# A change to a kernel

A Trainium2 kernel in raw Bass. Each change is traced through the code before it is run; then its result is given, and at the end why.

## The inputs

From the reference program:

~~~python
D_MODEL = 1024
BATCH = 1
SEQ = 1024
DEPTH = 1
CONV_DIM = D_MODEL
CONV_KERNEL = 31
POOL_DIM = D_MODEL
POOL_WINDOWS = (2, 4, 8, 16)
N_POOL_GROUPS = len(POOL_WINDOWS)
POOL_GROUP_DIM = POOL_DIM // N_POOL_GROUPS
POOL_OUT_GROUP_DIM = D_MODEL // N_POOL_GROUPS
D_FF = 2816
FFN_KERNEL = 3
IN_COLS = 2 * CONV_DIM + POOL_DIM + 2 * D_MODEL
EPS = 1e-6
kernel_name = "hybrid_gated_conformer_pool_block"
_drawn_inputs = setup_inputs
def setup_inputs(seed: int = 0) -> dict:
    key = jax.random.key(seed)
    ks = jax.random.split(key, 20)
    f32 = jnp.float32
    nrm = lambda k, shape: jax.random.normal(k, shape, f32)
    L, D = DEPTH, D_MODEL
    return {
        "x": nrm(ks[0], (BATCH, SEQ, D)),
        "w_in": nrm(ks[1], (L, D, IN_COLS)) * D ** -0.5,
        "b_in": nrm(ks[2], (L, IN_COLS)) * 0.02,
        "conv_dw_w": nrm(ks[3], (L, CONV_KERNEL, CONV_DIM)) * CONV_KERNEL ** -0.5,
        "conv_dw_b": nrm(ks[4], (L, CONV_DIM)) * 0.02,
        "conv_ln_g": 1.0 + 0.05 * nrm(ks[5], (L, CONV_DIM)),
        "conv_ln_b": 0.02 * nrm(ks[6], (L, CONV_DIM)),
        "conv_w_out": nrm(ks[7], (L, CONV_DIM, D)) * CONV_DIM ** -0.5,
        "pool_w": nrm(ks[8], (L, N_POOL_GROUPS, POOL_GROUP_DIM, POOL_OUT_GROUP_DIM)) * POOL_GROUP_DIM ** -0.5,
        "pool_scale": 1.0 + 0.05 * nrm(ks[9], (L, D)),
        "mix_w_out": nrm(ks[10], (L, D, D)) * D ** -0.5,
        "norm_mix": 1.0 + 0.05 * nrm(ks[11], (L, D)),
        "ffn_w_up": nrm(ks[12], (L, D, 2 * D_FF)) * D ** -0.5,
        "ffn_dw_w": nrm(ks[13], (L, FFN_KERNEL, 2 * D_FF)) * FFN_KERNEL ** -0.5,
        "ffn_dw_b": nrm(ks[14], (L, 2 * D_FF)) * 0.02,
        "ffn_w_down": nrm(ks[15], (L, D_FF, D)) * D_FF ** -0.5,
        "norm_ffn": 1.0 + 0.05 * nrm(ks[16], (L, D)),
        "norm_final": 1.0 + 0.05 * nrm(ks[17], (D,)),
    }
def setup_inputs(seed=0):
    import zlib
    import numpy as np
    out = dict(_drawn_inputs(seed))
    spreads = {}
    factors = {'b_in': 6.445,
     'conv_dw_b': 4.413,
     'conv_ln_g': 2.858,
     'conv_ln_b': 8.0,
     'ffn_dw_b': 4.066,
     'pool_scale': 3.492,
     'norm_ffn': 2.711}
    for name, (base, spread) in spreads.items():
        noise = np.random.default_rng([zlib.crc32(name.encode()), seed]).standard_normal(out[name].shape)
        drawn = base * np.exp(spread * noise) if base else spread * noise
        out[name] = __import__('jax').numpy.asarray(drawn.astype(out[name].dtype))
    for name, factor in factors.items():
        out[name] = (out[name] * factor).astype(out[name].dtype)
    return out
~~~

## The kernel

This version passes the check below. Parts that the changes do not touch are left out, as marked.

~~~python
EPS = 1e-6
P = 128
SEQ = 1024
HALF = SEQ // 2
PARTS = 4
PART = SEQ // PARTS
DM = 1024
KT = DM // P
TAPS = 31
PHASE = (TAPS + 1) // 2
PAD = PHASE - 1
WINDOWS = (2, 4, 8, 16)
NG = len(WINDOWS)
# ... lines 14 to 16 left out
CH = 8 * P
PLAIN = 2
BLOCK = 4 * HALF
# ... lines 20 to 29 left out
PAIR0 = 2
# ... lines 31 to 33 left out
CHUNK, TURN = {}, {}
# ... lines 35 to 39 left out
N_OUT = 5 * KT
# ... lines 41 to 44 left out
PRODUCTS = ("W11*B11", "S2*T2", "S1*T1", "S3*T3", "W12*B21", "W22*T4", "S4*B22")
NP7 = len(PRODUCTS)
P1, P6, P5, P7, P2, P4, P3 = range(NP7)
GP = KT - PAIR0
GATE_OPS = NP7 * GP
FIRST_GATE = CHUNK["a", PAIR0]
# ... lines 51 to 110 left out
def added_by(t):
    return sum(len(ADDED[q]) for q, _ in GROUPS[:t + 1])
# ... lines 113 to 115 left out
def sums_of(b):
    return sum({D6: 2, D5: 1, D7: 1}.get(q, 0) for q, _, _ in BLOCKS[:b + 1])
# ... lines 118 to 120 left out
LOADS = (
    "b0 b1 x0 u0 u1 even u2 u3 u4 u5 b2 b3 u6 u7 u8 u9 b4 u10 b5 b6 b7 x1 odd u11 u12 u13 u14 b8 u15 b9 u16 "
# ... lines 123 to 126 left out
BY_VECTOR = (
    "u8 u9 u10 a0 a1 u11 u12 u13 w8 u14 u15 w9 u16 u17 w10 a2 a3 w11 u18 u19 u20 u21 u22 u23 a4 w12 w13 a5 w14 "
    "a6 w15 a7 a8 w16 a9 a10 w17 w18 a11 w19 a12 w20 w21 w22 w23 a13 a14 u24 u25 u26 u27 u28 u29 w24 w25 w26 "
    "w27 w28 w29 w30 u30 u31 w31 u32 u33 w32 u34 u35 w33 w34 w35 a15 w36 w37 w38 a16 w39 w40 w41 a17 w42 u36 "
# ... lines 131 to 138 stand in the diff
    from contextlib import ExitStack
    f32, f32r = mybir.dt.float32, mybir.dt.float32r
    ACT = mybir.ActivationFunctionType
    ALU = mybir.AluOpType
# ... lines 143 to 148 left out
    with ctx:
# ... lines 150 to 157 left out
        def sems(*names):
            return [sem(n) for n in names]
        TS = KT * SEQ
        hi_f, h_hi = two_views("hi_f", "h_hi", TS)
        lo_f, h_lo = two_views("lo_f", "h_lo", TS)
        res, res_r = two_views("res", "res_r", TS)
        cv, cv_r = two_views("cv", "cv_r", TS)
        ga, ga_r = two_views("ga", "ga_r", TS)
        raw = sb("raw", 2 * CH)
        w_hi, w_lo = sb("w_hi", 2 * CH, f32r), sb("w_lo", 2 * CH, f32r)
        GLW = 2 * (PAD + HALF)
# ... lines 169 to 176 left out
        def slot(n, a=0, b=SEQ):
            return ps[:, n * SEQ + a:n * SEQ + b]
# ... lines 179 to 202 left out
        sq = [tmp[:, i * GLW:i * GLW + SEQ] for i in range(2)]
        def sq2(t):
            return sq[1][:, t % 2 * HALF:(t % 2 + 1) * HALF]
        def up_kept(t, s):
            return t[:, 6 * SEQ + s * CH:6 * SEQ + (s + 1) * CH]
        NORM2_AT = {KT + 1: (0, 1, 2), KT + 2: (3, 4), KT + 3: (5, 6), KT + 4: (7,)}
        raw_ffn = [tmp[:, 0:BLOCK], res[:, 0:BLOCK]]
        raw_down = [tmp[:, 0:BLOCK], tmp[:, BLOCK:2 * BLOCK], cv[:, 6 * SEQ:8 * SEQ], ga[:, 6 * SEQ:8 * SEQ], raw[:, 0:BLOCK]]
        w_sum = [tmp[:, 3 * SEQ + 64 + i * HALF:3 * SEQ + 64 + (i + 1) * HALF] for i in range(2)]
        acc_a = [raw[:, 0:SEQ], tile(res, 2), tile(res, 4)]
        acc_b = [raw[:, SEQ:2 * SEQ], tile(res, 3), tile(res, 5)]
        v1 = [res[:, 6 * SEQ + i * HALF:6 * SEQ + (i + 1) * HALF] for i in (1, 0)]
        u2, u3 = (res[:, 7 * SEQ + i * HALF:7 * SEQ + (i + 1) * HALF] for i in (1, 0))
        g_in = [tmp[:, (2 + i) * SEQ:(3 + i) * SEQ] for i in range(2)]
        def four(t, i, h=None):
# ... lines 218 to 226 stand in the diff
            return t[:, k * SEQ:(k + 2) * SEQ].rearrange("p (k n) -> p k n", k=2)[:, :, HALF:SEQ]
        def halves_of(t):
            return t.rearrange("p (k n) -> p k n", k=2)
        def gate_out(c, h):
            return tile(ga, c, *span(h)) if c == KT - 1 else second_half(hi_f, h)
# ... lines 232 to 237 left out
        gate_w = [raw[:, i * HALF:(i + 1) * HALF] for i in range(4)]
        def gate_op(w_t, n):
            return w_t[:, gate_slot(n) * HALF:(gate_slot(n) + 1) * HALF]
        def gate_bank(g, i):
            return bank(6 if (g, i) == (GP - 1, 2) else (0, 1, 7, 2, 3)[(3 * g + i) % 5])
# ... lines 243 to 251 stand in the diff
                return m_t[:, at:at + HALF]
            row, col = int(name[1]) - 1, int(name[2]) - 1
            return tile(h_t, 4 * row + k, *span(col))
# ... lines 255 to 258 left out
        U_HOME = ("B11", "T2", "T1", "T3", "B21", "B22")
        U_FREE = (P1, P6, P5, P7, P2, P3)
# ... lines 261 to 266 left out
        def u_tile(h_t, m_t, u):
            i, n = u % U_SLOTS, u_pieces(u)[1]
            name, k = U_HOME[i // 2], 2 * (i % 2)
            if name[0] == "T":
                at = (int(name[1]) - 1) * BLOCK + k * HALF
                return m_t[:, at:at + n * HALF].rearrange("p (k n) -> p k n", k=n)
            row, col = int(name[1]) - 1, int(name[2]) - 1
            at = (4 * row + k) * SEQ
# ... lines 275 to 287 left out
        def op_source(d):
            b, at = block_of(d)
# ... lines 290 to 292 left out
        POS_SUMS, POS_STD = 48, (0, 4, 8)
# ... lines 294 to 314 left out
        pw_hi = [ga_r[:, (4 + i) * SEQ:(4 + i) * SEQ + GW] for i in range(2)]
        pw_lo = [ga_r[:, (4 + i) * SEQ + GW:(4 + i) * SEQ + 2 * GW] for i in range(2)]
        gain_loaded, par_loaded, pw_loaded, out_stored = sems("gain_loaded", "par_loaded", "pw_loaded", "out_stored")
# ... lines 318 to 320 left out
        raw_loaded = [sem(f"raw_loaded{s}") for s in range(2)]
        split_go, w_hi_done, w_split, w_used = sems("split_go", "w_hi_done", "w_split", "w_used")
        consts, root_ready = sems("consts", "root_ready")
        inverted = sem("inverted")
        s1_half, s1_out, pool_mm = sems("s1_half", "s1_out", "pool_mm")
        var_done, std_done, bc_done = sems("var_done", "std_done", "bc_done")
        def norm(i, names):
            return {"nth": i + 1} | {n: sem(f"norm{i}_{n}") for n in names}
        n1 = [norm(p, ("val", "hi", "lo_v", "lo_p")) for p in range(NF)]
        pos_sum, third_half, val_half, first_glu = sems("pos_sum", "third_half", "val_half", "first_glu")
        pads, sums, pw_hi_done, pw_lo_done, p_mean, p_hi, p_lo = sems(
            "pads", "sums", "pw_hi_done", "pw_lo_done", "p_mean", "p_hi", "p_lo")
        gated = sem("gated")
        val_out, glu_done, conv_tap, conv_last, cv_done, cs_done, gb_done = sems(
# ... lines 335 to 341 stand in the diff
        n2 = [norm(NF + 1 + h, ("val", "hi", "lo_v", "lo_p")) for h in range(2)]
        x1_loaded = sem("x1_kept_most")
        x1_back = [sem(f"x1_back{i}") for i in range(MP)]
        x1_last = sem("x1_kept_last")
        t_sum, t_hi, t_lo = sems("t_sum", "t_hi", "t_lo")
        f_raw = [sem(f"f_raw{i}") for i in range(2)]
        f_sum, f_whi, f_wlo, f_used = sems("f_sum", "f_whi", "f_wlo", "f_used")
        f_v1, f_post = sems("f_v1", "f_post")
        f_acca, f_accb, f_ca1, f_ca, f_cb1, f_cb, f_gelu, f_g = sems(
# ... lines 351 to 355 left out
        g_t, g_hi, g_lo, d_sum, d_sum4, dn_ev = sems("g_t", "g_hi", "g_lo", "d_sum", "d_sum4", "dn_ev")
        half_sq, half_sum = sems("half_sq", "half_sum")
        x2_mm, x2_done, last_gain, last_scale, last_out = sems("x2_mm", "x2_done", "last_gain", "last_scale", "last_out")
        nf = [norm(NF + 3 + h, ("sq", "sum", "out")) for h in range(len(FINAL))]
        x1_kept = nc.dram_tensor("x1_kept", (KT * P, SEQ), f32, kind="Internal").ap()
        norm_dram, y_dram, a_dram = (nc.dram_tensor(n, (KT * P, w), f32, kind="Internal").ap().rearrange("(k p) n -> p k n", p=P)
# ... lines 362 to 364 left out
        def wait(eng, s, v):
            if not (isinstance(v, int) and v <= 0):
                eng.wait_ge(s, v)
# ... lines 368 to 370 left out
        def _(sp):
            x_s, x_d = res[:, :].rearrange("p (k n) -> p k n", k=KT), xT.rearrange("(k p) n -> p k n", p=P)
            x_p = x.rearrange("(k p) n -> p k n", p=P)
            def load_positions(k0, k1):
                sp.dma_start(x_pos[:, k0 * SEQ:k1 * SEQ].rearrange("p (k n) -> p k n", k=k1 - k0),
                             x_p[:, k0:k1, :]).then_inc(pos_loaded[k0], 16)
            def load_x(p, k0, k1):
                a, b = FIRST[p]
                sp.dma_start(x_s[:, k0:k1, a:b], x_d[:, k0:k1, a:b]).then_inc(x_loaded[p][k0], 16)
            def load_weights(n):
                s = n % 2
                sp.dma_start(raw[:, s * CH:(s + 1) * CH], wstream[n * P:(n + 1) * P, :]).then_inc(raw_loaded[s], 16)
# ... lines 383 to 400 left out
            def load_chunks(i0, i1):
                with sp.Fori(i0, i1) as i:
                    for s in range(2):
                        sp.wait_ge(w_split, 2 * i + s - 1)
                        sp.dma_start(raw[:, s * CH:(s + 1) * CH],
                                     wstream[bass.ds((2 * i + s) * P, P), :]).then_inc(raw_loaded[s], 16)
            def load_gates(g):
                for s in range(2):
                    if g == 0:
                        sp.wait_ge(w_split, FIRST_GATE - 1 + s)
                    elif s == 0:
                        sp.wait_ge(f_sum, 4 * g)
                        sp.wait_ge(f_wlo, NP7 * (g - 1) + P2 + 1)
                    else:
                        sp.wait_ge(f_wlo, NP7 * (g - 1) + P4 + 1)
                    load_weights(FIRST_GATE + 2 * g + s)
            def tiles(t, k0, k1):
                return t[:, k0 * SEQ:k1 * SEQ].rearrange("p (k n) -> p k n", k=k1 - k0)
            def keep_gate(c):
                sp.wait_ge(s1_out, gates_read(c - PAIR0, 4))
                sp.dma_start(halves_of(a_dram[:, c, :]), two_seconds(hi_f, 0)).then_inc(a_kept, 16)
            def keep_pooled(c):
# ... lines 423 to 468 stand in the diff
                sp.wait_ge(f_wlo, n)
                sp.dma_start(dst, wffn[b * P:(b + 1) * P, :]).then_inc(f_raw[b % 2], 16)
            g_d = g_dram.rearrange("(o i p) n -> p o i n", o=len(PIECES), p=P)
            def keep_even(i):
                sp.wait_ge(f_g, 2 * i + 1)
                wait(sp, e_kept[i % 2], 16 * (i // 2))
# ... lines 475 to 477 left out
            def keep_odd(i):
                sp.wait_ge(f_g, 2 * i + 2)
                wait(sp, o_kept[i % 2], 48 * (i // 2))
# ... lines 481 to 484 left out
            def load_u(u):
# ... lines 486 to 490 left out
                wait(sp, u_back[u % UNITS], 16 * (u // UNITS))
                sp.wait_ge(f_used, u_freed(u))
                sp.dma_start(u_raw(u), g_d[:, o, i:i + n, :]).then_inc(u_back[u % UNITS], 16)
            def load_block(b):
                q, m, c = BLOCKS[b]
                if b == 0:
                    sp.wait_ge(f_wlo, operand(FT - 1))
                elif b in (2, 3):
                    sp.wait_ge(f_used, operand(FT - 1, P4) + 1)
                else:
                    sp.wait_ge(f_wlo, FIRST_DOWN + ops_before_block(b))
# ... lines 502 to 510 left out
            def load_x1(m):
                if m == 0:
                    sp.wait_ge(f_wlo, FIRST_DOWN)
# ... lines 514 to 543 left out
            def store(f, k0, k1, done, n):
                a, b = FINAL[f]
                sp.wait_ge(done, n)
                sp.dma_start(o_d[:, k0:k1, a:b], x_s[:, k0:k1, a:b]).then_inc(out_stored, 16)
# ... lines 548 to 556 left out
        def _(pool):
# ... lines 558 to 564 left out
            def split(n, s, i):
                pool.wait_ge(raw_loaded[s], 16 * (i + 1))
                wait(pool, w_used, n - 3 if isinstance(n, int) and n < N_FIRST + 2 else n - 1)
                pool.sem_inc(split_go, 1)
                r, hi, lo = (t[:, s * CH:(s + 1) * CH] for t in (raw, w_hi, w_lo))
                pool.tensor_scalar(hi, r, 1.0, 0.0, ALU.mult, ALU.add).then_inc(w_hi_done, 1)
                pool.wait_ge(w_hi_done, n + 1)
                pool.tensor_tensor(lo, r, hi.bitcast(f32), ALU.subtract).then_inc(w_split, 1)
            def beside(what, i):
# ... lines 574 to 580 left out
                if what == "cs":
                    pool.wait_ge(cv_done, i + 1)
                    wait(pool, cs_done, i)
                    pool.tensor_tensor(csum, csum, tile(cv, i), ALU.add).then_inc(cs_done, 1)
                if what == "gb":
                    pool.wait_ge(s1_out, out_of(TURN["b", i]))
# ... lines 587 to 596 stand in the diff
                        pool.wait_ge(p_hi, 2 * i + j + 1)
                        pool.tensor_tensor(pp_lo[j], px[j][:, WPAD:], pp_hi[j].bitcast(f32), ALU.subtract).then_inc(p_lo, 1)
                if what == "w":
                    pool.wait_ge(pw_loaded, 16)
                    wait(pool, pool_mm, 2 * (i - 1))
# ... lines 602 to 605 left out
            def split_first(n):
                pool.wait_ge(raw_loaded[n % 2], 16 * (n // 2 + 1))
                r, (hi, lo) = raw[:, n % 2 * CH:(n % 2 + 1) * CH], first_w(n)
                pool.tensor_scalar(hi, r, 1.0, 0.0, ALU.mult, ALU.add).then_inc(w_hi_done, 1)
                pool.wait_ge(w_hi_done, n + 1)
                pool.tensor_tensor(lo, r, hi.bitcast(f32), ALU.subtract).then_inc(w_split, 1)
            def low_halves(z, a, b, bufs, ks=range(1, KT, 2)):
                for k in ks:
                    pool.wait_ge(z["hi"], k + 1)
# ... lines 615 to 620 left out
            for n in range(2, FIRST_GATE):
# ... lines 622 to 630 left out
            def gate_low(g, j, src):
                n = NP7 * g + j
                pool.wait_ge(f_whi, n + 1)
                pool.tensor_tensor(gate_op(w_lo, n), src, gate_op(w_hi, n).bitcast(f32), ALU.subtract).then_inc(f_wlo, 1)
# ... lines 635 to 648 stand in the diff
                gate_low(g, P5, s1)
                pool.wait_ge(f_sum, 4 * g + 3)
                gate_low(g, P7, w21)
                if g == 0:
                    beside("glu", KT - 1)
                gate_low(g, P2, w12)
                pool.wait_ge(f_wlo, NP7 * g + P5 + 1)
                pool.tensor_tensor(s1, s2, w12, ALU.add).then_inc(f_sum, 1)
                gate_low(g, P4, w22)
                pool.wait_ge(f_sum, 4 * g + 4)
                gate_low(g, P3, s1)
                if g == 1:
                    beside("cs", KT - 2)
            pool.sem_inc(w_split, 2 * GP)
            pool.sem_inc(w_hi_done, 2 * GP)
# ... lines 664 to 670 stand in the diff
            splits(N_OUT // 2 + 1, FIRST_LOW // 2)
            for n in range(FIRST_LOW, N_FFN):
                split(n, n % 2, n // 2)
                low_halves(n2[0], *span(0), None, (2 * (n - FIRST_LOW) + 1,))
            for n in range(N_FFN, N_FFN + 2):
                split(n, n % 2, n // 2)
            for n in range(N_FFN + 2, NCHUNKS):
                s = n % 2
                pool.wait_ge(raw_loaded[s], 16 * (n // 2 + 1))
                pool.wait_ge(w_used, N_FFN)
                hi, lo = up_kept(cv_r, s), up_kept(ga_r, s)
                pool.tensor_scalar(hi, raw[:, s * CH:(s + 1) * CH], 1.0, 0.0, ALU.mult, ALU.add).then_inc(w_hi_done, 1)
                pool.wait_ge(w_hi_done, n + 1)
                pool.tensor_tensor(lo, raw[:, s * CH:(s + 1) * CH], hi.bitcast(f32), ALU.subtract).then_inc(w_split, 1)
            low_halves(n2[1], *span(1), None)
            def w_low(n, src):
                pool.wait_ge(f_whi, n + 1)
                hi = ring_part(w_hi, h_hi, cv_r, ring_slot(n))
                lo = ring_part(w_lo, h_lo, ga_r, ring_slot(n))
                pool.tensor_tensor(lo, src, hi.bitcast(f32), ALU.subtract).then_inc(f_wlo, 1)
            def down_low(d):
                n, w = FIRST_DOWN + d, chunk_cols(OPS[d][2])
                pool.wait_ge(f_whi, n + 1)
                hi = ring_part(w_hi, h_hi, cv_r, ring_slot(n))[:, 0:w]
                lo = ring_part(w_lo, h_lo, ga_r, ring_slot(n))[:, 0:w]
                pool.tensor_tensor(lo, op_source(d), hi.bitcast(f32), ALU.subtract).then_inc(f_wlo, 1)
            def quarter(t, i):
                return t[:, i * HALF:(i + 1) * HALF]
            for p in range(PLAIN, FT):
                w, n, done = raw_ffn[p % 2], operand(p), 4 * (p - PLAIN + GP)
                w11, w12, w21, w22 = (quarter(w, i) for i in range(4))
# ... lines 702 to 705 left out
                else:
                    pool.wait_ge(f_wlo, n)
                pool.tensor_tensor(w_sum[0], w21, w22, ALU.add).then_inc(f_sum, 1)
                pool.wait_ge(f_sum, done + 1)
                if p == PLAIN:
                    pool.wait_ge(t_lo, 4 + 1)
                pool.tensor_tensor(w_sum[1], w_sum[0], w11, ALU.add).then_inc(f_sum, 1)
                if p == PLAIN:
                    pool.wait_ge(t_lo, 4 + 2)
                pool.tensor_tensor(w21, w11, w21, ALU.add).then_inc(f_sum, 1)
                w_low(n + P1, w11)
                pool.wait_ge(f_sum, done + 2)
                w_low(n + P6, w_sum[1])
                w_low(n + P5, w_sum[0])
                pool.wait_ge(f_sum, done + 3)
                w_low(n + P7, w21)
                w_low(n + P2, w12)
                pool.wait_ge(f_wlo, n + P2 + 1)
# ... lines 724 to 742 left out
        def _(act):
# ... lines 744 to 748 left out
            def square_sum(k):
                act.wait_ge(pos_loaded[k if k < 4 else k // 2 * 2], 16)
                x_k, at = x_pos[:, k * SEQ:(k + 1) * SEQ], POS_SUMS + k
# ... lines 752 to 759 left out
                act.activation(tile(h_hi, k, *FIRST[p]), n1_val(p, k), ACT.Copy).then_inc(n1[p]["hi"], 1)
# ... lines 761 to 780 left out
            def second_value(h):
                out = planes(tmp[:, GLW:2 * GLW])[:, :, PAD + h * PART:PAD + (h + 1) * PART]
                act.activation(out, apart(slot(3, *span(h))), ACT.Identity, bias=par1("b_in", 1)).then_inc(val_out if h else val_half, 1)
# ... lines 784 to 789 left out
            act.dma_start(norm_dram, res[:, :].rearrange("p (k n) -> p k n", k=KT)[:, :, HALF:SEQ]).then_inc(norm_kept, 16)
# ... lines 791 to 796 left out
            act.wait_ge(norm_kept, 16)
# ... lines 798 to 800 left out
            def read_out(turn, second, second_val, out_ap, func, **kw):
                for h in range(2):
                    act.wait_ge(*((s1_half, turn + 1) if h == 0 else (second, second_val)))
                    act.activation(out_ap[:, h * HALF:(h + 1) * HALF], slot(1, *span(h)), func, **kw).then_inc(s1_out, 1)
            def value(c, n):
                act.wait_ge(w_used, n + 1)
                wait(act, cv_done, c - 1)
                act.activation(glu_planes(c), apart(slot(0)), ACT.Identity, bias=par1("b_in", c)).then_inc(val_out, 1)
            def gate(c, turn, n):
                if c == 6:
                    act.wait_ge(p_lo, 2 * NG)
                for h in range(2):
                    act.wait_ge(*((s1_half, turn + 1) if h == 0 else (w_used, n + 1)))
                    act.activation(planes(tile(cv, c))[:, :, h * PART:(h + 1) * PART], apart(slot(1, *span(h))),
                                   ACT.Sigmoid, bias=par1("b_in", KT + c)).then_inc(s1_out, 1)
            def gate_a(c, turn, n):
                read_out(turn, w_used, n + 1, tile(ga, c), ACT.Sigmoid, bias=par1("b_in", 3 * KT + c))
            def gate_b(c, turn, n):
                wait(act, gb_done, c)
                if isinstance(c, int) and c == 0:
                    act.wait_ge(p_mean, 2 * NG)
                read_out(turn, w_used, n + 1, sgb, ACT.Sigmoid, bias=par1("b_in", 4 * KT + c))
            def pool_in(t, turn, n):
                wait(act, p_lo, 2 * (t // 2))
                read_out(turn, w_used, n + 1, px[t % 2][:, WPAD:], ACT.Identity, bias=par1("b_in", 2 * KT + t))
            def pool_hi(g):
                for j in range(2):
                    act.wait_ge(p_mean, 2 * g + j + 1)
                    wait(act, pool_mm, 2 * g)
                    act.activation(pp_hi[j], px[j][:, WPAD:], ACT.Copy).then_inc(p_hi, 1)
            def pool_out(g, turn):
                for m in range(2):
# ... lines 833 to 845 stand in the diff
                    act.wait_ge(raw_loaded[0], 16 * (FIRST_GATE // 2 + g + 1))
                s1, s2 = gate_sums(g)
                src, sums = ((gate_w[0], 0), (s2, 2), (s1, 1), (gate_w[2], 3), (gate_w[1], 0), (gate_w[3], 0), (s1, 4))[j]
                if sums:
                    act.wait_ge(f_sum, 4 * g + sums)
                if n < 4:
                    act.wait_ge(w_used, FIRST_GATE - 1 + n // 2)
                else:
                    act.wait_ge(f_used, gate_slot_free(n))
                act.activation(gate_op(w_hi, n), src, ACT.Copy).then_inc(f_whi, 1)
            handlers = {"g": gate, "a": gate_a, "b": gate_b, "p": pool_in}
            hi_after = {("p", 1): 0, ("m", 0): 1, ("m", 1): 2, ("m", 2): 3}
            for kind, i in START[3:]:
                if kind == "m":
                    pool_out(i, TURN[kind, i])
                elif kind == "v":
                    value(i, CHUNK[kind, i])
                else:
# ... lines 864 to 873 stand in the diff
                    gate_high(0, P6)
            def gate_first(g):
                act.wait_ge(f_used, NP7 * g + P1 + 1)
                if g >= 2:
                    act.wait_ge(f_post, gate_posted(g - 2, "c21"))
                act.activation(gate_v1[g % 2], gate_bank(g, 0), ACT.Copy).then_inc(f_v1, 1)
            def gate_a1(g):
                c = PAIR0 + g
                act.wait_ge(f_used, NP7 * g + P2 + 1)
                if PAIR0 < c < KT - 1:
                    act.wait_ge(a_kept, gates_kept(c - 1)[0])
                act.activation(gate_out(c, 0), gate_bank(g, 0), ACT.Sigmoid, bias=par1("b_in", 3 * KT + c)).then_inc(s1_out, 1)
            def gate_b_half(g, h):
                act.wait_ge(f_post, gate_posted(g, "c22" if h else "c21"))
                act.activation(sgb_half[h], sgb_half[h], ACT.Sigmoid, bias=par1("b_in", 4 * KT + PAIR0 + g)).then_inc(s1_out, 1)
            def gate_a2(g):
                act.wait_ge(f_post, gate_posted(g, "c12"))
                half = gate_out(PAIR0 + g, 1)
                act.activation(half, half, ACT.Sigmoid, bias=par1("b_in", 3 * KT + PAIR0 + g)).then_inc(s1_out, 1)
            def ln_squares(*cs):
                for c in cs:
                    act.wait_ge(ln["d"], c + 1)
                    wait(act, ln["sum"], c - 1)
                    act.activation(sq[c % 2], tile(cv, c), ACT.Square).then_inc(ln["sq"], 1)
            def ln_silu(*cs):
                for c in cs:
                    act.wait_ge(ln["n"], c + 1)
                    act.activation(tile(cv, c), tile(cv, c), ACT.Silu, bias=par1("ln_b", c), scale=par1("ln_g", c)).then_inc(ln["z"], 1)
            def z_high(h, *cs):
                for c in cs:
                    act.wait_ge(ln["z"], c + 1)
                    if h and c == 0:
                        act.wait_ge(a_kept, gates_kept(KT - 2)[0])
                        act.wait_ge(y_kept, gates_kept(KT - 2)[1])
                    used = (P1, P2, P2, P3)[2 * h + c // (KT // 2)]
                    act.wait_ge(f_used, GATE_OPS - NP7 + used + 1)
                    act.activation(tile(h_hi, c, *span(h)), together(tile(cv, c))[:, h * PART:(h + 1) * PART, :],
                                   ACT.Copy).then_inc(z_hi, 1)
# ... lines 912 to 997 left out
                act.activation(tile(h_hi, k, *span(h)), tile(res, k, *span(h)), ACT.Copy).then_inc(n2[h]["hi"], 1)
# ... lines 999 to 1008 left out
            def t_high(name, n_sum, src):
# ... lines 1010 to 1012 left out
                at = int(name[1]) - 1
# ... lines 1014 to 1043 left out
            def pair_high(p, j):
                w, done = raw_ffn[p % 2], 4 * (p - PLAIN + GP)
                if j == P1:
                    act.wait_ge(f_raw[p % 2], 16 * ((p - PLAIN) // 2 + 1))
                at, sums = {P1: (0, 0), P6: (None, 2), P5: (None, 1), P7: (2, 3), P2: (1, 0), P4: (3, 0), P3: (1, 4)}[j]
# ... lines 1049 to 1145 left out
                act.activation(nf_sq[j % 2] if j else nf_total[:, HALF:SEQ], tile(res, k, HALF, SEQ), ACT.Square).then_inc(nf[0]["sq"], 1)
# ... lines 1147 to 1160 left out
                act.activation(nf_sq[t % 2][:, 0:PART], tile(res, LAST_TILES[t % 2], *FINAL[f]), ACT.Square).then_inc(nf[f]["sq"], 1)
# ... lines 1162 to 1188 left out
        def _(dve):
# ... lines 1190 to 1246 left out
            def conv(c, between={}):
                base = c * (3 * PHASE - 1)
                if isinstance(c, int) and c == 0:
                    dve.wait_ge(first_glu, 5)
                else:
                    dve.wait_ge(glu_done, 2 * c)
                wait(dve, cv_done, c)
                acc_b, acc_e, acc_o = bank(4), bank(5), bank(6)
                n = 0
                for u in range(PHASE):
                    if u in between:
                        between[u]()
                    back = PHASE - 1 - u
                    sums = [(acc_b, glu_both(c, back), both_w[:, bass.ds(c * PHASE + u, 1)]),
                            (acc_e, glu(c, 0, back), par1("conv_w", c * TAPS + 2 * u))]
                    if back:
                        sums.append((acc_o, glu(c, 1, back - 1), par1("conv_w", c * TAPS + 2 * u + 1)))
                    for acc, x, w in sums:
                        if u == 0:
                            dve.tensor_scalar(acc, x, w, None, ALU.mult).then_inc(conv_tap, 1)
                        else:
                            dve.wait_ge(conv_tap, base + n - 2)
                            out = x if acc is acc_o and back == 1 else acc
                            dve.scalar_tensor_tensor(out=out, in0=x, scalar=w, in1=acc, op0=ALU.mult,
                                                     op1=ALU.add).then_inc(conv_tap, 1)
                        n += 1
                even, odd = (cv[:, bass.ds(c * SEQ + i * HALF, HALF)] for i in range(2))
                bias = par1("conv_b", c)
                dve.wait_ge(conv_tap, base + n)
                dve.tensor_tensor(odd, acc_b, glu(c, 1), ALU.subtract).then_inc(conv_last, 1)
                dve.scalar_tensor_tensor(out=even, in0=glu(c, 1, 1), scalar=bias, in1=acc_e, op0=ALU.add,
                                         op1=ALU.add).then_inc(conv_last, 1)
                dve.wait_ge(conv_last, 2 * c + 2)
                dve.scalar_tensor_tensor(out=odd, in0=odd, scalar=bias, in1=acc_e, op0=ALU.add,
                                         op1=ALU.subtract).then_inc(cv_done, 1)
# ... lines 1282 to 1299 left out
            conv(0)
            dve.wait_ge(norm_kept, 16)
            conv(1, {4: lambda: pool_mean(0)})
            for c in range(2, 5):
                pool_mean(c - 1)
                conv(c)
# ... lines 1306 to 1313 stand in the diff
                dve.wait_ge(f_v1, g + 1)
                dve.wait_ge(f_used, NP7 * g + P6 + 1)
                if PAIR0 < c < KT - 1:
                    dve.wait_ge(a_kept, gates_kept(c - 1)[0])
                dve.tensor_tensor(gate_out(c, 1), gate_v1[g % 2], gate_bank(g, 1), ALU.subtract).then_inc(f_post, 1)
            def gate_c22(g):
                dve.wait_ge(f_used, NP7 * g + P7 + 1)
                dve.wait_ge(gb_done, PAIR0 + g)
                if g == 0:
                    dve.wait_ge(f_sum, 4)
# ... lines 1324 to 1326 left out
            def gate_c21(g):
                dve.wait_ge(f_used, NP7 * g + P4 + 1)
                if g == 0:
                    dve.wait_ge(f_wlo, NP7)
                dve.tensor_tensor(sgb_half[0], gate_bank(g, 1), gate_v1[g % 2], ALU.subtract).then_inc(f_post, 1)
            def gate_c12(g):
                dve.wait_ge(f_used, NP7 * g + P3 + 1)
                dve.wait_ge(f_post, gate_posted(g, "u2"))
                half = gate_out(PAIR0 + g, 1)
                dve.tensor_tensor(half, half, gate_bank(g, 2), ALU.add).then_inc(f_post, 1)
            def gate_pooled(g):
                c = PAIR0 + g
                dve.wait_ge(y_kept, pooled_back(c))
                dve.wait_ge(s1_out, gates_read(g, 2 if g == GP - 2 else 3))
# ... lines 1341 to 1361 stand in the diff
            gate_c21(2)
            dve.wait_ge(cs_done, KT - 1)
            dve.wait_ge(cv_done, KT)
            dve.tensor_tensor(csum, csum, tile(cv, KT - 1), ALU.add).then_inc(cs_done, 1)
            last_of(2)
            dve.wait_ge(ln["mean"], 2)
            def centre(*cs):
                for c in cs:
                    dve.tensor_tensor(tile(cv, c), tile(cv, c), slot(2), ALU.subtract).then_inc(ln["d"], 1)
            def add_square(*ks):
                for k in ks:
                    dve.wait_ge(ln["sq"], k + 1)
                    wait(dve, ln["sum"], k)
                    if k == 0:
                        dve.tensor_copy(csum, sq[0]).then_inc(ln["sum"], 1)
                    else:
                        dve.tensor_tensor(csum, csum, sq[k % 2], ALU.add).then_inc(ln["sum"], 1)
            centre(0, 1, 2)
            gate_u2(3)
# ... lines 1381 to 1398 left out
            def ln_scaled(*cs):
                for c in cs:
                    if c == 0:
                        dve.wait_ge(bc_done, ln["nth"])
                    dve.tensor_tensor(tile(cv, c), tile(cv, c), slot(2), ALU.mult).then_inc(ln["n"], 1)
            def z_low(h, *cs):
                for c in cs:
                    dve.wait_ge(z_hi, KT * h + c + 1)
                    if h and c == 0:
                        dve.wait_ge(f_wlo, GATE_OPS)
                    if h and c == 2:
                        dve.wait_ge(f_post, gate_posted(GP - 1, "c21"))
# ... lines 1411 to 1416 left out
            gate_u2(5)
# ... lines 1418 to 1420 left out
            z_low(0, 0, 1, 2)
            gate_c21(5)
            z_low(0, 3, 4, 5, 6, 7)
# ... lines 1424 to 1430 stand in the diff
                for j in range(2):
                    m = 2 * i + j
                    dve.wait_ge(w_used, N_OUT + m + 1)
                    dve.tensor_tensor(slot(j), slot(j), tile(ga, m), ALU.mult).then_inc(co_a, 1)
                    dve.wait_ge(co_a, m + 1)
                    dve.tensor_tensor(tile(res, m), slot(j), tile(res, m), ALU.add).then_inc(co_m, 1)
                    dve.wait_ge(co_hi, m + 1)
                    dve.tensor_tensor(tile(ga_r, m), tile(res, m), tile(cv_r, m).bitcast(f32), ALU.subtract).then_inc(co_lo, 1)
# ... lines 1439 to 1453 left out
            def norm2(h, k):
# ... lines 1455 to 1460 left out
                if k % 2:
                    dve.wait_ge(z["hi"], k)
# ... lines 1463 to 1489 left out
            def t_low(name, n, src):
                dve.wait_ge(t_hi, 4 + n)
                at = 2 * (int(name[1]) - 1)
# ... lines 1493 to 1578 left out
            def weight_sum(b):
                dve.wait_ge(d_raw[block_place(b)[0]], 16 * block_count(b))
                if BLOCKS[b][0] == D6:
                    w11, w12, w21, w22 = (quarter_of(b, i) for i in range(4))
# ... lines 1583 to 1623 left out
                dve.tensor_tensor(total, total, nf_sq[j][:, 0:PART], ALU.add).then_inc(nf[f]["sum"], 1)
# ... lines 1625 to 1665 left out
        def _(pe):
# ... lines 1667 to 1713 left out
            def broadcast(z, dst, std):
                n = dst.shape[-1] // P
                pe.wait_ge(inverted, z["nth"])
                for j in range(n):
                    col = small[:, std + n + j:std + n + j + 1]
                    last = nc.tensor.matmul(dst[:, j * P:(j + 1) * P], col.to_broadcast([P, P]), ident[:, :], start=True, stop=True)
                last.then_inc(bc_done, 1)
# ... lines 1721 to 1730 left out
            def first(n, k, dst, a, b):
                hi, lo = first_w(n)
# ... lines 1733 to 1778 left out
            def through_slot1(kind_n, s, turn):
                pe.wait_ge(w_split, kind_n + 1)
                for h in range(2):
                    wait(pe, s1_out, 2 * turn + h - 1)
# ... lines 1783 to 1790 left out
            def pool_map(g, turn):
                pe.wait_ge(pw_lo_done, g + 1)
                pe.wait_ge(p_lo, 2 * (g + 1))
                for m in range(2):
                    for h in range(2):
                        pe.wait_ge(s1_out, 2 * (turn + m) + h - 1)
                        for k in range(2):
                            c = (2 * k + m) * P
                            last = three(slot(1, *span(h)), pw_hi[g % 2][:, c:c + P], pw_lo[g % 2][:, c:c + P],
# ... lines 1800 to 1802 left out
            for kind, i in START[N_FIRST:]:
                if kind == "m":
                    pool_map(i, TURN[kind, i])
                elif kind == "v":
                    value(i, CHUNK[kind, i], CHUNK[kind, i] % 2)
                else:
# ... lines 1809 to 1816 stand in the diff
                n = NP7 * g + j
                pe.wait_ge(f_wlo, n + 1)
                hi, lo = gate_op(w_hi, n), gate_op(w_lo, n)
                for k in range(4):
                    mm = three(gate_bank(g, i), hi[:, k * P:(k + 1) * P], lo[:, k * P:(k + 1) * P],
                               *gate_moving(PRODUCTS[j].partition("*")[2], k), first and k == 0, k == 3, not first)
                mm.then_inc(f_used, 1)
            for g in range(GP):
                if g == 0:
                    pe.wait_ge(val_out, KT - 1)
                elif g == 1:
                    pe.wait_ge(s1_out, out_of(TURN[LAST_PLAIN]))
                else:
# ... lines 1830 to 1854 stand in the diff
                gate_product(g, P4, 1, False)
                pe.wait_ge(f_post, gate_posted(g, "c22"))
                gate_product(g, P3, 2, False)
                if g == 2:
                    for h in range(2):
                        mean_of(slot(2, *span(h)), csum[:, h * HALF:(h + 1) * HALF], (cs_done, KT), ln["mean"])
            pe.sem_inc(w_used, 2 * GP)
            pe.wait_ge(f_post, gate_posted(GP - 1, "c21"))
# ... lines 1863 to 2067 left out
~~~

## The check

Each version is built for the chip and then run in the instruction-level simulator with its race detector on. The run must end, and the outputs must be finite and agree with the reference within bounds. A version can fail by a data race, a semaphore race, a deadlock, NaN or inf, wrong values, a read of memory that it has not written, or a refusal by the build. The simulator fills memory that was never written with NaN and refuses most reads of bytes that still belong to an earlier tile.

## Change 1, to the kernel above

~~~diff
--- before.py
+++ after.py
@@ -131,8 +131,8 @@
     "u37 w43 u38 u39 a18 u40 u41 a19"
 ).split()
 BESIDE = {4: ["w0", "w1"], 5: ["glu1"], 8: ["lo0", "cs0"], 9: ["glu2"], 12: ["lo1", "cs1", "w2"],
-          13: ["glu3"], 16: ["lo2", "cs2", "w3"], 17: ["glu4"], 20: ["cs3"], 21: ["lo3"], 22: ["glu5", "gb0"],
-          23: ["gb1"], 25: ["glu6", "cs4", "b0"], 26: ["b1", "cs5"]}
+          13: ["glu3"], 16: ["lo2", "cs2", "w3"], 17: ["glu4"], 20: ["cs3", "b0"], 21: ["lo3"], 22: ["glu5", "gb0"],
+          23: ["gb1"], 25: ["glu6", "cs4"], 26: ["b1", "cs5"]}
 def build(nc, x, xT, wstream, wffn, pool_w, params, outT):
     import concourse.bass as bass
     from concourse import mybir
@@ -218,9 +218,12 @@
             if h is None:
                 return t[:, i * SEQ:i * SEQ + BLOCK].rearrange("p (k n) -> p k n", k=4)
             return t[:, i * SEQ:(i + 4) * SEQ].rearrange("p (k n) -> p k n", k=4)[:, :, h * HALF:(h + 1) * HALF]
-        T_AT = {"T4": 0, "T1": 2, "T3": 4, "T2": 6}
+        T_HI = {"T4": 0, "T1": 2, "T3": 4, "T2": 6}
+        T_LO = {"T2": 0, "T1": 2, "T3": 4, "T4": 6}
+        def t_hi_place(name):
+            return four(ga_r, T_HI[name])
         def t_place(t, name):
-            return four(t, T_AT[name])
+            return four(t, T_LO[name])
         def second_half(t, k):
             return tile(t, k, HALF, SEQ)
         def two_seconds(t, k):
@@ -243,9 +246,9 @@
         def gates_read(g, n):
             return out_of(TURN[LAST_PLAIN]) + 4 * g + n
         def gates_kept(c):
-            return 16 * c, 16 * (NG + 2 * (c - 1) + (c == KT - 2))
+            return 16 * c, 16 * (NG + 2 * (c - 1))
         def pooled_back(c):
-            return gates_kept(KT - 2)[1] if c == KT - 1 else 16 * (NG + 2 * (c - 1) - 1)
+            return 16 * (NG + 2 * (c - 1) - 1)
         def moving(h_t, m_t, name, k):
             if name[0] == "T":
                 at = (int(name[1]) - 1) * BLOCK + k * HALF
@@ -335,7 +338,7 @@
             "val_out", "glu_done", "conv_tap", "conv_last", "cv_done", "cs_done", "gb_done")
         ln = norm(NF, ("mean", "d", "sq", "sum", "n", "z"))
         z_hi, z_lo = sems("z_hi", "z_lo")
-        norm_kept, y_kept, a_kept = sems("norm_kept", "y_kept", "a_kept")
+        norm_kept, y_kept, a_kept, t_back = sems("norm_kept", "y_kept", "a_kept", "t_back")
         co_a, co_m, co_hi, co_lo = sems("co_a", "co_m", "co_hi", "co_lo")
         x1_done = sem("x1_done")
         n2_sq, n2_sum = sems("n2_sq", "n2_sum")
@@ -423,46 +426,56 @@
                 sp.wait_ge(gb_done, c + 1)
                 sp.dma_start(halves_of(y_dram[:, c, :]), pooled(c)).then_inc(y_kept, 16)
             def load_pooled(c):
-                sp.wait_ge(y_kept, pooled_back(c - 1) if c == KT - 1 else gates_kept(c - 1)[1])
+                sp.wait_ge(y_kept, gates_kept(c - 1)[1])
                 if c == PAIR0:
                     sp.wait_ge(w_used, FIRST_GATE)
                 elif c == KT - 1:
-                    sp.wait_ge(f_used, NP7 * (GP - 1) + P6 + 1)
+                    sp.wait_ge(f_used, NP7 * (GP - 1) + P4 + 1)
                 sp.dma_start(pooled(c), halves_of(y_dram[:, c, :])).then_inc(y_kept, 16)
             load_chunks(2, FIRST_GATE // 2 - 1)
             sp.wait_ge(w_split, FIRST_GATE - 3)
             load_weights(FIRST_GATE - 2)
             sp.wait_ge(gb_done, PAIR0)
+            sp.wait_ge(y_kept, 16 * 2)
             sp.dma_start(y_dram[:, 0:2, :], tiles(res, 0, 2)).then_inc(y_kept, 16)
+            sp.wait_ge(y_kept, 16 * 3)
+            for name, k in (("T3", 0), ("T2", 4)):
+                sp.dma_start(t_place(res, name), norm_dram[:, k:k + 4, :]).then_inc(norm_kept, 16)
             sp.wait_ge(w_split, FIRST_GATE - 2)
             load_weights(FIRST_GATE - 1)
-            sp.wait_ge(y_kept, 16 * NG)
-            for name, k in (("T3", 0), ("T2", 4)):
-                sp.dma_start(t_place(res, name), norm_dram[:, k:k + 4, :]).then_inc(norm_kept, 16)
             sp.wait_ge(s1_out, out_of(TURN["a", 1]))
             sp.dma_start(a_dram[:, 0:2, :], tiles(ga, 0, 2)).then_inc(a_kept, 16)
             load_gates(0)
             load_pooled(PAIR0)
-            for c in range(PAIR0, KT - 1):
+            for c in range(PAIR0, KT - 2):
                 load_gates(c - PAIR0 + 1)
-                if c == KT - 2:
-                    load_pooled(c + 1)
                 keep_gate(c)
                 keep_pooled(c)
-                if c < KT - 2:
-                    load_pooled(c + 1)
-            sp.wait_ge(f_sum, 4 * GP)
-            sp.wait_ge(f_wlo, GATE_OPS - NP7 + P2 + 1)
-            load_weights(N_OUT)
-            sp.wait_ge(f_wlo, GATE_OPS - NP7 + P4 + 1)
-            load_weights(N_OUT + 1)
-            for k0, k1, j in ((6, 7, P6), (2, 4, P5), (4, 6, P7), (0, 2, P4)):
-                sp.wait_ge(f_used, GATE_OPS - NP7 + j + 1)
-                if k0 == 6:
-                    sp.wait_ge(a_kept, gates_kept(k0)[0])
-                    sp.wait_ge(y_kept, gates_kept(k0)[1])
-                sp.dma_start(tiles(ga, k0, k1), a_dram[:, k0:k1, :]).then_inc(a_kept, 16)
-                sp.dma_start(tiles(res, k0, k1), y_dram[:, k0:k1, :]).then_inc(a_kept, 16)
+                load_pooled(c + 1)
+            load_gates(GP - 1)
+            sp.wait_ge(ln["sum"], KT)
+            for s in range(2):
+                sp.wait_ge(raw_loaded[s], 16 * (N_OUT // 2))
+                sp.dma_start(sq[s], wstream[(N_OUT + s) * P:(N_OUT + s + 1) * P, :]).then_inc(raw_loaded[s], 16)
+            def gates_back(k0, k1, done):
+                sp.wait_ge(*done)
+                sp.dma_start(tiles(ga, k0, k1), a_dram[:, k0:k1, :]).then_inc(norm_kept, 16)
+            def pooled_again(k0, k1, done):
+                sp.wait_ge(*done)
+                sp.dma_start(tiles(res, k0, k1), y_dram[:, k0:k1, :]).then_inc(norm_kept, 16)
+            def last_used(j):
+                return f_used, GATE_OPS - NP7 + j + 1
+            pooled_again(0, 2, last_used(P6))
+            gates_back(2, 4, last_used(P5))
+            pooled_again(2, 4, last_used(P5))
+            gates_back(4, 6, last_used(P7))
+            pooled_again(4, 6, last_used(P7))
+            keep_gate(KT - 2)
+            keep_pooled(KT - 2)
+            load_pooled(KT - 1)
+            gates_back(0, 2, last_used(P4))
+            gates_back(KT - 2, KT - 1, (a_kept, gates_kept(KT - 2)[0]))
+            pooled_again(KT - 2, KT - 1, (y_kept, gates_kept(KT - 2)[1]))
             load_chunks(N_OUT // 2 + 1, NCHUNKS // 2)
             o_d = outT.rearrange("(k p) n -> p k n", p=P)
             def ffn_weights(b, dst, n):
@@ -587,10 +600,9 @@
                     pool.tensor_tensor(tile(res, i), sgb, tile(res, i), ALU.mult).then_inc(gb_done, 1)
                 if what == "b":
                     name, k = (("T1", 0), ("T4", 4))[i]
-                    pool.wait_ge(norm_kept, 48)
-                    pool.wait_ge(y_kept, 16 * NG)
+                    pool.wait_ge(y_kept, 16 * NG if i else 16)
                     pool.tensor_tensor(t_place(res, name), four(h_hi, k, 0).bitcast(f32), four(h_lo, k, 0).bitcast(f32),
-                                       ALU.add).then_inc(norm_kept, 1)
+                                       ALU.add).then_inc(t_back, 1)
                 if what == "lo":
                     wait(pool, pool_mm, 2 * i)
                     for j in range(2):
@@ -635,14 +647,15 @@
             for g in range(GP):
                 w11, w12, w21, w22 = gate_w
                 s1, s2 = gate_sums(g)
-                gate_low(g, P1, w11)
-                pool.wait_ge(raw_loaded[1], 16 * (FIRST_GATE // 2 + g + 1))
+                for s in range(2):
+                    pool.wait_ge(raw_loaded[s], 16 * (FIRST_GATE // 2 + g + 1))
                 wait(pool, f_wlo, NP7 * g)
                 if g == 0:
                     pool.wait_ge(gb_done, PAIR0)
                 pool.tensor_tensor(s1, w21, w22, ALU.add).then_inc(f_sum, 1)
                 pool.wait_ge(f_sum, 4 * g + 1)
                 pool.tensor_tensor(s2, s1, w11, ALU.add).then_inc(f_sum, 1)
+                gate_low(g, P1, w11)
                 pool.wait_ge(f_sum, 4 * g + 2)
                 gate_low(g, P6, s2)
                 pool.tensor_tensor(w21, w11, w21, ALU.add).then_inc(f_sum, 1)
@@ -664,7 +677,7 @@
             for s, j in ((0, P2), (1, P3)):
                 pool.wait_ge(raw_loaded[s], 16 * (N_OUT // 2 + 1))
                 pool.wait_ge(f_used, GATE_OPS - NP7 + j + 1)
-                r, hi, lo = (t[:, s * CH:(s + 1) * CH] for t in (raw, w_hi, w_lo))
+                r, (hi, lo) = sq[s], (t[:, s * CH:(s + 1) * CH] for t in (w_hi, w_lo))
                 pool.tensor_scalar(hi, r, 1.0, 0.0, ALU.mult, ALU.add).then_inc(w_hi_done, 1)
                 pool.wait_ge(w_hi_done, N_OUT + s + 1)
                 pool.tensor_tensor(lo, r, hi.bitcast(f32), ALU.subtract).then_inc(w_split, 1)
@@ -833,13 +846,14 @@
                     read_out(turn + m, pool_mm, 2 * g + m + 1, tile(res, 2 * g + m), ACT.Copy, scale=par1("scale", 2 * g + m))
                 if g:
                     act.wait_ge(s1_out, out_of(turn + 1))
+                    wait(act, y_kept, (0, 0, 16, 16 * 3)[g])
                     act.dma_start(y_dram[:, 2 * g:2 * g + 2, :], res[:, 2 * g * SEQ:2 * (g + 1) * SEQ].rearrange(
                         "p (k n) -> p k n", k=2)).then_inc(y_kept, 16)
             def gate_t(name, n):
                 act.wait_ge(t_sum, n)
                 if name == "T4":
                     act.wait_ge(a_kept, 16)
-                act.activation(t_place(ga_r, name), t_place(res, name), ACT.Copy).then_inc(t_hi, 1)
+                act.activation(t_hi_place(name), t_place(res, name), ACT.Copy).then_inc(t_hi, 1)
             def gate_high(g, j):
                 n = NP7 * g + j
                 if j == P1:
@@ -864,10 +878,11 @@
                     handlers[kind](i, TURN[kind, i], CHUNK[kind, i])
                 if (kind, i) in hi_after:
                     pool_hi(hi_after[kind, i])
-                if (kind, i) == ("a", 1):
-                    gate_t("T2", 3)
+                if (kind, i) == ("a", 0):
                     gate_t("T1", 3)
                     gate_t("T3", 3)
+                    gate_t("T2", 3)
+                if (kind, i) == ("a", 1):
                     gate_t("T4", 4)
                 if (kind, i) == ("v", KT - 1):
                     gate_high(0, P1)
@@ -1306,8 +1321,8 @@
             conv(5)
             def gate_t_low(name, n):
                 dve.wait_ge(t_hi, n)
-                dve.wait_ge(t_sum, 4)
-                dve.tensor_tensor(t_place(res_r, name), t_place(res, name), t_place(ga_r, name).bitcast(f32),
+                dve.wait_ge(t_sum, 4 if name in ("T2", "T4") else 3)
+                dve.tensor_tensor(t_place(res_r, name), t_place(res, name), t_hi_place(name).bitcast(f32),
                                   ALU.subtract).then_inc(t_lo, 1)
             def gate_u2(g):
                 c = PAIR0 + g
@@ -1341,21 +1356,22 @@
                 dve.tensor_tensor(pooled(c), halves_of(sgb), pooled(c), ALU.mult).then_inc(gb_done, 1)
             t1, t2, t3, t4 = (t_place(res, name) for name in ("T1", "T2", "T3", "T4"))
             def gate_t_sums():
-                dve.wait_ge(norm_kept, 48 + 1)
+                dve.wait_ge(norm_kept, 48)
+                dve.wait_ge(t_back, 1)
                 dve.tensor_tensor(t1, t1, t3, ALU.subtract).then_inc(t_sum, 1)
                 dve.wait_ge(t_sum, 1)
                 dve.tensor_tensor(t3, t3, t2, ALU.subtract).then_inc(t_sum, 1)
                 dve.wait_ge(t_sum, 2)
                 dve.tensor_tensor(t2, t1, t2, ALU.add).then_inc(t_sum, 1)
             def gate_t4():
-                dve.wait_ge(norm_kept, 48 + 2)
+                dve.wait_ge(t_back, 2)
                 dve.wait_ge(t_sum, 3)
                 dve.tensor_tensor(t4, t4, t2, ALU.subtract).then_inc(t_sum, 1)
             def last_of(g):
                 gate_c12(g)
                 gate_pooled(g)
-            conv(6, {5: gate_t_sums, 6: gate_t4, 8: lambda: gate_t_low("T2", 1), 9: lambda: gate_t_low("T1", 2),
-                     10: lambda: gate_t_low("T3", 3), 11: lambda: gate_t_low("T4", 4), 15: lambda: gate_u2(0)})
+            conv(6, {0: gate_t_sums, 3: lambda: gate_t_low("T1", 1), 4: lambda: gate_t_low("T3", 2), 5: gate_t4,
+                     6: lambda: gate_t_low("T2", 3), 9: lambda: gate_t_low("T4", 4), 14: lambda: gate_u2(0)})
             conv(7, {1: lambda: gate_c22(0), 3: lambda: gate_c21(0), 4: lambda: last_of(0), 6: lambda: gate_u2(1),
                      8: lambda: gate_c22(1), 10: lambda: gate_c21(1), 11: lambda: last_of(1), 13: lambda: gate_u2(2),
                      15: lambda: gate_c22(2)})
@@ -1424,7 +1440,7 @@
             gate_c12(5)
             z_low(1, 0, 1, 2, 3, 4, 5, 6, 7)
             gate_pooled(5)
-            dve.wait_ge(a_kept, gates_kept(KT - 2)[0] + 16 * 8)
+            dve.wait_ge(norm_kept, 48 + 16 * 8)
             dve.wait_ge(s1_out, gates_read(GP - 1, 4))
             dve.wait_ge(gb_done, KT)
             with dve.Fori(0, KT // 2) as i:
@@ -1809,8 +1825,8 @@
                     through_slot1(CHUNK[kind, i], CHUNK[kind, i] % 2, TURN[kind, i])
             def gate_moving(name, k):
                 if name[0] == "T":
-                    at = T_AT[name] * SEQ + k * HALF
-                    return ga_r[:, at:at + HALF], res_r[:, at:at + HALF]
+                    hi, lo = T_HI[name] * SEQ + k * HALF, T_LO[name] * SEQ + k * HALF
+                    return ga_r[:, hi:hi + HALF], res_r[:, lo:lo + HALF]
                 row, col = int(name[1]) - 1, int(name[2]) - 1
                 return tile(h_hi, 4 * row + k, *span(col)), tile(h_lo, 4 * row + k, *span(col))
             def gate_product(g, j, i, first):
@@ -1830,25 +1846,25 @@
                     pe.wait_ge(f_post, gate_posted(g - 2, "c21"))
                 gate_product(g, P1, 0, True)
                 if g == 0:
-                    pe.wait_ge(t_lo, 1)
+                    pe.wait_ge(t_lo, 3)
                 elif g >= 2:
                     pe.wait_ge(f_post, gate_posted(g - 2, "c12"))
                 gate_product(g, P6, 1, True)
                 if g == 0:
-                    pe.wait_ge(t_lo, 2)
+                    pe.wait_ge(t_lo, 1)
                 elif g < GP - 1:
                     pe.wait_ge(s1_out, gates_read(g - 1, 1))
                 gate_product(g, P5, 2, True)
                 if g == 4:
                     variance(slot(3), [((ln["sum"], KT), csum)], var_done, KT)
                 if g == 0:
-                    pe.wait_ge(t_lo, 3)
+                    pe.wait_ge(t_lo, 2)
+                if g == 4:
+                    broadcast(ln, slot(2), 16)
                 pe.wait_ge(f_post, gate_posted(g, "u2"))
                 gate_product(g, P7, 1, False)
                 pe.wait_ge(f_v1, g + 1)
                 gate_product(g, P2, 0, False)
-                if g == 4:
-                    broadcast(ln, slot(2), 16)
                 if g == 0:
                     pe.wait_ge(t_lo, 4)
                 pe.wait_ge(f_post, gate_posted(g, "u3"))
~~~

### Trace

1. Hunks in order.
- `BESIDE`: `b0` moves from chunk 25 to 20.
- `T_AT` splits into `T_HI` (ga, unchanged) and `T_LO` (res, with T2 and T4 swapped).
- `gates_kept`, `pooled_back`: new y_kept counts. New semaphore `t_back`.
- SP: earlier T3/T2 loads; chunks 40 and 41 go into `sq`; the reloads are reordered and count on norm_kept.
- Pool: `b` waits; gate loop order; the source of chunks 40/41.
- ACT: y_kept waits before its y_dram stores; `gate_t` order.
- DVE: T sums, lows and placement in conv(6); the final norm_kept wait.
- PE: T addresses, t_lo values, and `broadcast` earlier at g == 4.

2. Can a y_kept wait be met by a different store? ACT g=1 has no wait (16). ACT g=2 has `wait(act, y_kept, (0, 0, 16, 16 * 3)[g])`, so it starts after 16 and gives 32. SP waits `16 * 2` and stores tiles 0-1, giving 48. ACT g=3 waits 48 and gives 64. The stores are a strict chain, so every threshold names one full set. The Trainium skill's page on DMA warns that DMAs sharing a semaphore can fill each other's counts; here none of these are in flight together.

3. Does that chain deadlock? ACT g=3 needs SP's store, which needs gb_done 2, hence `gb1` at Pool's chunk 23 and the read-out of ("b",1). If ("m",3) preceded ("b",1) on ACT, the two would block each other. `START` is left out. The printed schedule has `lo3` at 21 and `gb1` at 23, which fits b1 before or near m3 but does not settle it. This stays a risk.

4. T placement in res. `four(t, i)` covers BLOCK = 2 SEQ, two tiles. T1 is in tiles 2-3: Pool `b0` waits y_kept 16, the g=1 store that read them. T3 (4-5) and T2 (0-1) are loaded after 48, which covers g=2 and SP's own store. T4 (6-7) waits 64, the g=3 store. `b0` reads first halves of h_hi and h_lo; the y_kept 16 chain runs through PE products that followed those writes. T1 is summed only after `t_back, 1` and norm_kept 48 (16 + 2 × 16).

5. Highs. ACT order after ("a",0) is T1, T3, T2, then T4 after ("a",1): t_hi 1, 2, 3, 4. T3's high lands in ga tiles 4-5, where `pw_hi` and `pw_lo` lived. t_sum 3 no longer implies y_kept 64, so is pool_map(3) finished? ACT's own `read_out(..., pool_mm, 2 * g + m + 1, ...)` waits for pool_mm 8 in m3; that protects it if m3 precedes a0 in `START`, again an unprinted line. ("a",0) falls late, beside glu6 at 25, while m3 follows lo3 at 21.

6. Lows are in place. T1's low waits t_hi 1 and t_sum 3; T1's last reader is the third sum. T3's last reader is sum 2. T2's low waits t_sum 4, after T4's sum has read T2. T4 waits t_hi 4. t_lo: T1 1, T3 2, T2 3, T4 4. PE waits P6 (T2) 3, P5 (T1) 1, P7 (T3) 2, P4 (T4) 4: all match. `gate_moving` takes hi from T_HI and lo from T_LO, the places written.

7. Conv(6) ordering. At u=0 DVE waits norm_kept 48 and t_back 1; neither needs ACT past a0. At u=5 it waits t_back 2: `b1` at chunk 26 waits y_kept 64, ACT's g=3 store. ACT's gate_t T1 needs only t_sum 3, given at u=0. No cycle is visible here.

8. Later y_kept arithmetic. load_pooled(2): waits 64, gives 80 = pooled_back(2). keep_pooled(2) gives 96 = 16·(4+2). For c=6: pooled_back 208, kept 224. For c=7: load waits 224, gives 240 = 16·15. All agree.

9. Reloads. Tiles 0-1 of res after P6 (T2 low); ga and res 2-3 after P5 (T1); 4-5 after P7 (T3); ga 0-1 after P4 (T4 high); ga 6 long after P6; res 6-7 after P4, since `load_pooled(KT - 1)` waits P4 first. Is a_dram 2-5 stored before it is read? gate_u2(4) waits a_kept 80, PE's g=4 P7 waits that f_post, and g=5's f_used follows. y_dram 2-5: SP's load_pooled(6) waited 192. Eight reloads each add 16, matching `48 + 16 * 8`.

10. keep(6) now follows g=5's P7. z_high(1,0) waits for it, but only after `f_used` P2, itself after P7; keep_pooled(6) needs gb_done 7 from gate_pooled(4). gate_u2(5) and gate_a1(5) have c = 7 and skip a_kept. No cycle.

11. Chunks 40 and 41. CH = SEQ = 1024, so `sq[s]` fits. `ln["sum"]` 8 closes the last DVE read of sq. raw_loaded is 320 before and 336 after; Pool waits 336. Chunk 42 into raw slot 0 waits w_split 41, after the whole gate loop. f32 SBUF inputs are legal for Pool. Whether an unprinted tmp user overlaps sq during g=5 is not shown.

12. Gate loop: both raw_loaded waits come first; `f_wlo, NP7 * g` is reached by Pool's own earlier lows, so s1 and s2 are free. P1's low merely comes later, still as the first f_wlo of its gate, so the numbering holds.

13. `broadcast` before P7 at g == 4 waits `inverted`. slot(2), banks 4-5, is not in gate_bank, and the centring reads precede the squares behind ln["sum"] 8. If the inverse stood after gate_c22(4) (P7) on DVE, or the std after gate_a1(4) on ACT, PE would hang. Those lines, 1381 to 1398 and 912 to 997, are left out.

14. Weighing. No printed line yields a fault. The remaining risks are deadlocks at step 3 and step 13, and the ga overlap at step 5, all resting on unseen order. The riskiest new access is the reload of res tiles 6-7 over T4's low, closed by `NP7 * (GP - 1) + P4 + 1`. The forecast is a pass, with deadlock as the likeliest alternative.

Verdict before the run: it passes the check (chance of passing: 73 in 100).

### Result

The version passed the check. It also gave the right result on a Trainium2 chip.

## Why change 1 passed

A near version failed with a semaphore race:

~~~text
SemaphoreRace: Activation (I-2361) waits for semaphore $116 raw_loaded0 >= 320, which can be met by SP (I-164) (incremented it to 320) and also by SP (I-168) (incremented it to 336): on hardware the wait may pass after either.
~~~

From that version to this one:

~~~diff
--- before.py
+++ after.py
@@ -456,4 +456,5 @@
             sp.wait_ge(ln["sum"], KT)
             for s in range(2):
+                sp.wait_ge(raw_loaded[s], 16 * (N_OUT // 2))
                 sp.dma_start(sq[s], wstream[(N_OUT + s) * P:(N_OUT + s + 1) * P, :]).then_inc(raw_loaded[s], 16)
             def gates_back(k0, k1, done):
~~~

The fragile place is SP's new load of chunks 40 and 41 into `sq[s]`, which counts on the same `raw_loaded[s]` as gate 5's chunks. The first gate chunk is 40 - 12 = 28, so at g = 5 ACT's `raw_loaded[0], 16 * (FIRST_GATE // 2 + g + 1)` is 16 · 20 = 320.

The near version had only `sp.wait_ge(ln["sum"], KT)` in front, which says nothing about gate 5's load. Its message names that wait: 320 could be met by I-164 reaching 320 or I-168 reaching 336. I-168 is likely the `sq[0]` load. The DMA page says two DMAs in flight on one semaphore can fill each other's counts, so ACT could read `raw` before it landed (not run on a chip).

`sp.wait_ge(raw_loaded[s], 16 * (N_OUT // 2))` also waits for 320, so the next load is issued only after the earlier one has fully counted. Pool's 320 waits in the gate loop and its 336 waits for chunks 40 and 41 then each have one meaning.

In the earlier passing kernel, `f_sum` at 4 * GP and `f_wlo` stood before `load_weights(N_OUT)`; Pool reaches them only after both of gate 5's chunks have landed. The rule comes from the message and the DMA page.

The trace in hindsight. The forecast was right, but no step settled the deciding point. Step 11 states "raw_loaded is 320 before and 336 after" without quoting SP's wait or asking whether both loads could be in flight. Step 14 likewise names the res 6-7 reload as riskiest.

Step 10's "but only after f_used P2" is not shown by `z_high` itself: in `z_high` the `a_kept` and `y_kept` waits stand before the `f_used` wait. No cycle follows in the printed lines.

Steps 3, 5, 11 and 13 leaned on left-out lines. The result settles for this build the hang doubts of 3 and 13, and shows no fault from the overlaps doubted in 5 and 11.

To carry over. When a DMA is moved earlier and keeps its completion semaphore, check, for each wait on that semaphore that does not count the new DMA, that the new one is issued after that wait or after the increments which that wait counts, because a wait on unrelated work gives neither order.
